# A change to a kernel

A Trainium2 kernel in raw Bass. Each change is traced through the code before it is run; then its result is given, and at the end why.

## The inputs

From the reference program:

~~~python
D_MODEL = 1024
BATCH = 1
SEQ = 512
DEPTH = 2
N_MIXERS = 2
N_GLA_LAYERS = (DEPTH + 1) // 2
N_SWA_LAYERS = DEPTH // 2
GLA_HEADS = 4
GLA_DK = D_MODEL // 2
GLA_DV = D_MODEL
GLA_HK = GLA_DK // GLA_HEADS
GLA_HV = GLA_DV // GLA_HEADS
GLA_GATE_RANK = 16
GLA_GATE_NORMALIZER = 16.0
GLA_CHUNK = 64
GLA_IN = 2 * GLA_DK + 2 * GLA_DV + GLA_GATE_RANK
SWA_HEAD_DIM = 64
SWA_Q_HEADS = D_MODEL // SWA_HEAD_DIM
SWA_GROUP = 8
SWA_KV_HEADS = SWA_Q_HEADS // SWA_GROUP
SWA_WINDOW = 128
SWA_BLOCK = SWA_WINDOW
SWA_IN = (SWA_Q_HEADS + 2 * SWA_KV_HEADS) * SWA_HEAD_DIM
D_FF = 4 * D_MODEL
NORM_EPS = 1e-6
POOL_WINDOWS = (2, 4, 8, 16)
POOL_GROUP = D_MODEL // 8
POOL_WIDTH = POOL_GROUP * len(POOL_WINDOWS)
SSM_D_INNER = D_MODEL
SSM_HEAD_DIM = 64
SSM_HEADS = SSM_D_INNER // SSM_HEAD_DIM
SSM_GROUPS = 2
SSM_STATE = 128
SSM_CONV = 4
SSM_CHUNK = 128
SSM_CONV_DIM = SSM_D_INNER + 2 * SSM_GROUPS * SSM_STATE
EVEN_IN = POOL_WIDTH + SSM_D_INNER + SSM_CONV_DIM + SSM_HEADS
def setup_inputs(seed=0):
    out = dict(first_inputs(seed))
    for name, value in second_inputs(seed + 1).items():
        if name != "x":
            out[name + "_2"] = value
    return out
def setup_inputs(seed=0):
    import zlib
    import numpy as np
    out = dict(_drawn_inputs(seed))
    spreads = {}
    factors = {'gla_b_gate_up': 8.0,
     'swa_sinks': 7.274,
     'pool_scale_2': 3.714,
     'conv_b_2': 8.0,
     'd_skip_2': 8.0,
     'ssm_norm_w_2': 4.522,
     'q_norm_w_2': 8.0,
     'kv_norm_w_2': 5.023,
     'fgate_b_2': 29.944}
    for name, (base, spread) in spreads.items():
        noise = np.random.default_rng([zlib.crc32(name.encode()), seed]).standard_normal(out[name].shape)
        drawn = base * np.exp(spread * noise) if base else spread * noise
        out[name] = __import__('jax').numpy.asarray(drawn.astype(out[name].dtype))
    for name, factor in factors.items():
        out[name] = (out[name] * factor).astype(out[name].dtype)
    return out
~~~

## The kernel

This version passes the check below. Parts that the changes do not touch are left out, as marked.

~~~python
import itertools
from contextlib import ExitStack
from dataclasses import dataclass
import numpy as np
import concourse.bass as bass
from concourse import mybir
F32 = mybir.dt.float32
F32R = mybir.dt.float32r
U32 = mybir.dt.uint32
BF16 = mybir.dt.bfloat16
ALU = mybir.AluOpType
ACT = mybir.ActivationFunctionType
# ... lines 13 to 16 left out
D = 1024
# ... lines 18 to 21 left out
TAIL = 6
# ... lines 23 to 80 left out
def program(nc, d, out):
    with ExitStack() as ctx:
# ... lines 83 to 255 left out
        def weight_in(e, w, i):
# ... lines 257 to 265 left out
            for c, n, ap, *inner in stream[i]:
# ... lines 267 to 269 left out
                elif len(ap.shape) == 3:
# ... lines 271 to 300 left out
        def gemm(e, w, name, kind, src, nk, xs, banks, ready, held, mw=P, head=None, tail=0, late=False):
# ... lines 302 to 352 left out
            for kc in range(k0, k1):
# ... lines 354 to 359 left out
                if late and kc < 2:
                    turns = ([(0, 0), (0, 1)], [(1, 0), (1, 1), (0, 2), (0, 3), (1, 2), (1, 3)])[kc]
                for k, m in turns:
# ... lines 363 to 367 left out
                    elif m == n - 1:
# ... lines 369 to 372 left out
            for m in range(count(k1) if tail else 0):
                for kc in range(k1, nk):
# ... lines 375 to 383 left out
                    elif m == count(kc) - 1:
# ... lines 385 to 475 left out
        def pe_rms_close(e, w, name, wsrc, nk, xs, ready, held, evict="sum", head=None, fill=None):
            for kc in gemm(e, w, name + ".0", "T", wsrc(0), nk, xs, BB, ready, held, head=head, late=fill is not None):
# ... lines 478 to 535 left out
        def act_rms_close(e, w, name, nk, other, gain, normed, free, head=None):
# ... lines 537 to 550 left out
            late = weight_steps(weight_hi, e, w, name + ".1", nk, nk - TAIL)
            for _ in range(5):
                next(late)
# ... lines 554 to 556 left out
            else:
                run(late)
# ... lines 559 to 562 left out
            run(late)
# ... lines 564 to 619 left out
        def pe_ln_close(e, w, name, wsrc, nk, xs, ready, held, b0, b1, late=False):
            steps = gemm(e, w, name + ".0", "T", wsrc(0), nk, xs, b0, ready, held, late=late)
# ... lines 622 to 716 left out
        def act_ln_close(e, w, name, nk, b1, free, last=False):
            yield from weight_steps(weight_hi, e, w, name + ".0", nk)
            run(weight_steps(weight_hi, e, w, name + ".1", nk - TAIL))
            late = weight_steps(weight_hi, e, w, name + ".1", nk, nk - TAIL)
            for _ in range(4):
                next(late)
            if not last:
                for j in range(3):
                    act_feat(e, w, name, 0, b1, None, free, [j])
                    next(late, None)
                act_feat(e, w, name, 0, b1, None, free, [3])
            else:
                run(late)
                w.wait_ge(po, "rstd", name, 2)
                w.wait_ge(ve, "centred", name, 2)
                e.activation(X[:, 2, :], X[:, 2, :], ACT.Copy, scale=ST[:, 78:79]).then_inc(
                    sc.sem, sc.tick("scaled", name))
        def pool_ln_rstd(e, w, name, t):
            w.wait_ge(ve, "var", name, t)
            e.tensor_tensor(ST[:, 76 + t:77 + t], ST[:, 72 + t:73 + t], CK[:, C_PW:C_PW + 1], ALU.pow).then_inc(
                po.sem, po.tick("rstd", name, t))
        def pool_ln_last(e, w, name, nk, b_):
            run(weight_steps(weight_lo, e, w, name + ".0", nk))
            run(weight_steps(weight_lo, e, w, name + ".1", nk))
            for t in range(3):
                pool_ln_rstd(e, w, name, t)
            w.wait_ge(sc, "scaled", name)
            for z in range(2):
                if z:
                    pool_ln_rstd(e, w, name, 3)
                c = slice(512 * z, 512 * z + 512)
                e.tensor_tensor(X[:, 2, c], X[:, 2, c], b_[:, c], ALU.add).then_inc(po.sem, po.tick("x", name, 2, z))
        def pool_ln_close(e, w, name, nk):
            run(weight_steps(weight_lo, e, w, name + ".0", nk))
            run(weight_steps(weight_lo, e, w, name + ".1", nk - TAIL))
            for t in range(4):
                pool_ln_rstd(e, w, name, t)
            w.wait_ge(ve, "x", name, 3)
            run(weight_steps(weight_lo, e, w, name + ".1", nk, nk - TAIL))
        def hidden(name):
            return lambda kc, half: [(ve, "hid", name, kc)]
        PRODUCTS = ("p1", "p7", "p6", "p4", "p5", "p2", "p3")
        PLACE = {"p1": (0, 0), "p7": (2, 1), "p6": (2, 0), "p4": (2, 0), "p5": (2, 1), "p2": (0, 0), "p3": (0, 1)}
        OPENS = ("p1", "p7", "p6", "p3")
        FREED = {"p4": 0, "p5": 1, "p3": 3, "p2": 2}
        @dataclass
        class Down:
            name: str
            w: object
            hid: object
            oh: object
            ol: object
            n: int
            key: str
            room: tuple
            y: object
            scale: object
            def half(self, c, z):
                return self.hid[:, (2 * c + z) % self.hid.shape[1], :, :]
            def quarter(self, c, k, t):
                return self.half(c, k)[:, :, 256 * t:256 * t + 256]
            def made(self, c, z):
                return ve, self.key, self.name, 4 * (2 * c + z) + 3
            def operand(self, q):
                c, p = q // 7, PRODUCTS[q % 7]
                if p in ("p6", "p5", "p3"):
                    p6 = 7 * c + 2
                    at = {"p6": (ve, "asum", self.name, p6), "p5": (ve, "asum", self.name, p6),
                          "p3": (ve, "asum", self.name, 7 * c + 6)}[p]
                    return self.quarter(c, 0, 1 if p == "p5" else 0), at
                if p == "p7":
                    return hZ, (ve, "asum", self.name, q)
                if p == "p1":
                    return self.quarter(c, 0, 0), self.made(c, 0)
                return self.quarter(c, 1, 1 if p == "p4" else 0), self.made(c, 1)
        def raw_tile(b, k):
            return hR[:, b, k, :]
        def raw_in(e, w, D, c, b, k):
            if c:
                w.wait_ge(lo, first[D.name, c - 1, ("p4", "p5", "p2", "p3")[b]] + k)
            else:
                w.wait_ge(*D.room)
            r = 1024 * c + 512 * (b // 2) + P * k
            n = 512 * (b % 2)
            e.dma_start(raw_tile(b, k), D.w[r:r + P, n:n + 512]).then_inc(raw[b][k].sem, raw[b][k].tick(D.name, c, by=16))
        def raw_first(D, at):
            for j, (b, k) in enumerate(itertools.product((0, 1, 3, 2), range(4))):
                raw_at.setdefault(at[j], []).append((D, 0, b, k))
        def walk(n, order):
            for k in range(n):
# ... lines 807 to 815 stand in the diff
                stream.append(src(kc))
            i = first[part, kc]
            s, (xh, xl) = i % NS, AHL[kc]
            w.wait_ge(lo, i)
            for half in range(2):
                for at in ready(kc, half):
                    w.wait_ge(*at)
            for m in range(4):
                if kc == 0 and held.get(b[m]):
                    w.wait_ge(*held[b[m]])
                o, c = PS[b[m]][:, :], slice(m * P, (m + 1) * P)
                e.matmul(o, WH[:, s, c], xh, start=kc == 0, stop=False)
                e.matmul(o, WH[:, s, c], xl, start=False, stop=False)
                q = e.matmul(o, WL[:, s, c], xh, start=False, stop=kc == 7)
                if kc == 7:
                    q.then_inc(mm.sem, mm.tick("done", part, m))
            if kc < 7:
                q.then_inc(mm.sem, mm.tick("used", i))
            else:
                mm.name("used", i)
        def weight_source(D, c, p, k, i):
            if p == "p7":
                return WS[:, i % NS, :], ve, "wsum", D.name, c, p, k
            if p in ("p6", "p4", "p5"):
                return raw_tile(1 if p == "p5" else 0, k), ve, "wsum", D.name, c, p, k
            b = {"p1": 0, "p2": 2, "p3": 3}[p]
            return raw_tile(b, k), raw[b][k], D.name, c
        def pe_down(e, w, D, held, c, r, banks):
            p, q = PRODUCTS[r], 7 * c + r
            if (D.name, c, p) not in first:
                first[D.name, c, p] = i0 = len(stream)
                for k in range(4):
                    stream.append([(0, 512, None)])
                    mixed[i0 + k] = weight_source(D, c, p, k, i0 + k)
                    if p in FREED and c + 1 < D.n:
                        raw_at.setdefault(i0 + k + NS, []).append((D, c + 1, FREED[p], k))
            i0, pair = first[D.name, c, p], banks[2:4] if p in ("p7", "p4", "p2") else banks[0:2]
            w.wait_ge(ve, "op", D.name, q)
            for k in range(4):
                s = (i0 + k) % NS
                w.wait_ge(lo, i0 + k)
                for z in range(2):
                    if k == 0 and held.get(pair[z]):
                        w.wait_ge(*held[pair[z]])
                    o, x = PS[pair[z]][:, :], slice(z * P, (z + 1) * P)
                    xh, xl = D.oh[:, q % 2, k, x], D.ol[:, q % 2, k, x]
                    e.matmul(o, xh, WH[:, s, :], start=k == 0 and p in ("p1", "p7", "p2"), stop=False, skip_group_check=True)
                    e.matmul(o, xh, WL[:, s, :], start=False, stop=False, skip_group_check=True)
                    m = e.matmul(o, xl, WH[:, s, :], start=False, stop=k == 3, skip_group_check=True)
                    if k == 3:
                        m.then_inc(mm.sem, mm.tick("product", D.name, q, z))
                if k < 3:
                    m.then_inc(mm.sem, mm.tick("used", i0 + k))
                else:
                    mm.name("used", i0 + k)
            for z in range(2):
                held[pair[z]] = (ve, "summed", D.name, q, z)
        def act_op(e, w, D, q):
            if q >= 7 * D.n:
                return
            source, at = D.operand(q)
            w.wait_ge(*at)
            if q >= 2:
                w.wait_ge(mm, "product", D.name, q - 2, 1)
            e.activation(D.oh[:, q % 2, :, :], source, ACT.Copy).then_inc(sc.sem, sc.tick("op", D.name, q))
        def dve_op(e, w, D, q):
            if q >= 7 * D.n:
                return
            w.wait_ge(sc, "op", D.name, q)
            e.tensor_tensor(D.ol[:, q % 2, :, :], D.operand(q)[0], D.oh[:, q % 2, :, :].bitcast(F32),
                            ALU.subtract).then_inc(ve.sem, ve.tick("op", D.name, q))
        def dve_operand_sums(e, w, D, q):
            if q >= 7 * D.n:
                return
            c, p = q // 7, PRODUCTS[q % 7]
            a11, a21, a12, a22 = D.quarter(c, 0, 0), D.quarter(c, 0, 1), D.quarter(c, 1, 0), D.quarter(c, 1, 1)
            if p == "p7":
                w.wait_ge(*D.made(c, 0))
                e.tensor_tensor(hZ, a11, a21, ALU.subtract).then_inc(ve.sem, ve.tick("asum", D.name, q))
            elif p == "p6":
                w.wait_ge(*D.made(c, 1))
                e.tensor_tensor(a21, a21, a22, ALU.add).then_inc(ve.sem, ve.tick("s1", D.name, c))
                w.wait_ge(ve, "s1", D.name, c)
                w.wait_ge(ve, "op", D.name, 7 * c)
                e.tensor_tensor(a11, a21, a11, ALU.subtract).then_inc(ve.sem, ve.tick("asum", D.name, q))
            elif p == "p3":
                w.wait_ge(ve, "op", D.name, 7 * c + 2)
                e.tensor_tensor(a11, a12, a11, ALU.subtract).then_inc(ve.sem, ve.tick("asum", D.name, q))
        def dve_weight_sums(e, w, D, q):
            if q >= 7 * D.n:
                return
            c, p = q // 7, PRODUCTS[q % 7]
            if p == "p7":
                for k in range(4):
                    i = first.get((D.name, c, p), 0) + k
                    w.wait_ge(raw[3][k], D.name, c)
                    w.wait_ge(raw[1][k], D.name, c)
                    w.wait_ge(lo, i - NS)
                    e.tensor_tensor(WS[:, i % NS, :], raw_tile(3, k), raw_tile(1, k), ALU.subtract).then_inc(
                        ve.sem, ve.tick("wsum", D.name, c, p, k))
            elif p == "p6":
                for k0 in (0, 2):
                    b11, b12, b22 = (hR[:, b, k0:k0 + 2, :] for b in (0, 1, 3))
                    for k in (k0, k0 + 1):
                        w.wait_ge(raw[0][k], D.name, c)
                        w.wait_ge(ve, "wsum", D.name, c, "p7", k)
                    e.tensor_tensor(b12, b12, b11, ALU.subtract).then_inc(ve.sem, ve.tick())
                    for k in (k0, k0 + 1):
                        ve.name("wsum", D.name, c, "p5", k)
                        w.wait_ge(lo, first.get((D.name, c, "p1"), 0) + k)
                    w.wait_ge(ve, "wsum", D.name, c, "p5", k0)
                    e.tensor_tensor(b11, b22, b12, ALU.subtract).then_inc(ve.sem, ve.tick())
                    for k in (k0, k0 + 1):
                        ve.name("wsum", D.name, c, p, k)
            elif p == "p4":
                for k0 in (0, 2):
                    b11, b21 = hR[:, 0, k0:k0 + 2, :], hR[:, 2, k0:k0 + 2, :]
                    for k in (k0, k0 + 1):
                        w.wait_ge(raw[2][k], D.name, c)
                        w.wait_ge(lo, first.get((D.name, c, "p6"), 0) + k)
                    e.tensor_tensor(b11, b21, b11, ALU.subtract).then_inc(ve.sem, ve.tick())
                    for k in (k0, k0 + 1):
                        ve.name("wsum", D.name, c, p, k)
        def dve_summed(e, w, D, q, banks):
            p = PRODUCTS[q % 7]
            pair, (t0, cg) = banks[2:4] if p in ("p7", "p4", "p2") else banks[0:2], PLACE[p]
            for z in range(2):
                t, b = t0 + z, PS[pair[z]]
                y = D.y[:, t, cg * 512:(cg + 1) * 512]
                w.wait_ge(mm, "product", D.name, q, z)
                if q >= 7 or p not in OPENS:
                    w.wait_ge(ve, "part", D.name, t, cg)
                    e.tensor_tensor(y, b[:, :], y, ALU.add).then_inc(ve.sem, ve.tick("summed", D.name, q, z))
                elif D.scale is None:
                    e.tensor_copy(y, b[:, :]).then_inc(ve.sem, ve.tick("summed", D.name, q, z))
                else:
                    e.scalar_tensor_tensor(y, y, D.scale, b[:, :], ALU.mult, ALU.add).then_inc(
                        ve.sem, ve.tick("summed", D.name, q, z))
                ve.name("part", D.name, t, cg)
        def act_period(e, w, D, c, groups, order, closed):
            for kind, k in walk(8 * len(groups), order):
                if kind == "product":
                    for j in range(4):
                        weight_hi(e, w, first[D.name, c, PRODUCTS[k]] + j + NS)
                    act_op(e, w, D, 7 * c + k + 2)
                else:
                    weight_hi(e, w, first[f"{D.name}.up{groups[k // 8]}", k % 8] + NS)
                    if k % 8 == 7:
# ... lines 964 to 969 stand in the diff
                    dve_op(e, w, D, late + 2)
# ... lines 971 to 978 stand in the diff
        def pool_period(e, w, D, c, groups, order):
            for kind, k in walk(8 * len(groups), order):
                if kind == "product":
                    for j in range(4):
                        weight_lo(e, w, first[D.name, c, PRODUCTS[k]] + j + NS)
                else:
                    weight_lo(e, w, first[f"{D.name}.up{groups[k // 8]}", k % 8] + NS)
        MLP = [Down(f"mlp{j}", d["mlp_w_down"][j], hM, hOH, hOL, 3, "squared", (mm, "feat", ("gla.out", "swa.out")[j], 1, 3),
                    Y, None) for j in range(2)]
        MLP_PERIODS = (((2, 3), WIDE), ((4, 5), WIDE), ((6,), NARROW))
        def period_banks(c, o=0):
            return ((BB, BA), (BA, BB))[(c + o) % 2]
        def pe_mlp(e, w, name, layer, ready, held, mid):
            D, up = MLP[layer], d["mlp_w_up"][layer]
            def group(g, b, head=None):
                run(gemm(e, w, f"{name}.up{g}", "F", cols(up, g * 512, 512), 8, AHL, b, ready, held, head=head))
            def closed(g, b):
                for m in range(4):
                    held[b[m]] = (sc, "relu", name, 4 * g + m)
            group(0, BB, mid)
            closed(0, BB)
            group(1, BA)
            closed(1, BA)
            if not raw_at or (D, 0, 0, 0) not in itertools.chain(*raw_at.values()):
                i = first[f"{name}.up1"]
                raw_first(D, [i + j // 2 for j in range(12)] + [i + 6 + j for j in range(4)])
            for c, (groups, order) in enumerate(MLP_PERIODS):
                b, banks = period_banks(c)
                for kind, k in walk(8 * len(groups), order):
                    if kind == "product":
                        pe_down(e, w, D, held, c, k, banks)
                        continue
                    g = groups[k // 8]
                    pe_up(e, w, f"{name}.up{g}", cols(up, g * 512, 512), k % 8, b, ready, held)
                    if k % 8 == 7:
                        closed(g, b)
            group(7, BA)
            closed(7, BA)
            dn = d["mlp_w_down"][layer][3072:4096, :]
            pe_rms_close(e, w, name, lambda cg: cols(dn, cg * 512, 512), 8, MLP_LAST, hidden(name), held)
        def act_mlp(e, w, name, layer, gain, normed, head):
            D = MLP[layer]
            def closed(g, b):
                for m in range(4):
                    n = 4 * g + m
                    w.wait_ge(mm, "done", f"{name}.up{g}", m)
                    if g < 6:
                        e.activation(D.half(g // 2, g % 2)[:, m, :], PS[b[m]][:, :], ACT.Relu).then_inc(
                            sc.sem, sc.tick("relu", name, n))
                        continue
                    k, j = n % 2, n - 24
                    if j > 1:
                        w.wait_ge(ve, "hid", name, j - 2)
                    e.activation(HT[:, k, :], PS[b[m]][:, :], ACT.Relu).then_inc(sc.sem, sc.tick("relu", name, n))
                    w.wait_ge(sc, "relu", name, n)
                    e.activation(MLP_LAST[j][0], HT[:, k, :], ACT.Square).then_inc(sc.sem, sc.tick("square", name, j))
            head()
            run(weight_steps(weight_hi, e, w, f"{name}.up0", 8))
            closed(0, BB)
            for kc in weight_steps(weight_hi, e, w, f"{name}.up1", 8):
                if kc == 3:
                    act_op(e, w, D, 0)
                    act_op(e, w, D, 1)
            closed(1, BA)
            for c, (groups, order) in enumerate(MLP_PERIODS):
                b = period_banks(c)[0]
                act_period(e, w, D, c, groups, order, lambda g: closed(g, b))
            run(weight_steps(weight_hi, e, w, f"{name}.up7", 8))
            closed(7, BA)
            act_rms_close(e, w, name, 8, mlp_part(name), gain, normed, [(mm, "done", name + ".1", 3)])
        def mlp_part(name):
            return lambda t, cg: (Y[:, t, cg * 512:(cg + 1) * 512], (ve, "part", name, t, cg))
        def dve_mlp(e, w, name, layer, w_row, wtok, gain, normed, head):
            D = MLP[layer]
            def closed(g):
                for m in range(4):
                    n = 4 * g + m
                    if g < 6:
                        h = D.half(g // 2, g % 2)[:, m, :]
                        w.wait_ge(sc, "relu", name, n)
                        e.tensor_tensor(h, h, h, ALU.mult).then_inc(ve.sem, ve.tick("squared", name, n))
                        continue
                    k, j = n % 2, n - 24
                    w.wait_ge(sc, "square", name, j)
                    e.tensor_tensor(HT[:, k, :], HT[:, k, :], HT[:, k, :], ALU.mult).then_inc(ve.sem, ve.tick())
                    w.wait_ge(ve)
                    e.tensor_tensor(MLP_LAST[j][1], HT[:, k, :], MLP_LAST[j][0].bitcast(F32), ALU.subtract).then_inc(
                        ve.sem, ve.tick("hid", name, j))
            head()
            closed(0)
# ... lines 1069 to 1071 left out
            closed(1)
            for c, (groups, order) in enumerate(MLP_PERIODS):
                dve_period(e, w, D, c, groups, order, closed, period_banks(c)[1])
            closed(7)
            dve_rms_close(e, w, name, mlp_part(name), w_row, wtok, gain, normed, [(mm, "done", name + ".1", 3)])
        def pool_mlp(e, w, name, layer, normed):
            run(weight_steps(weight_lo, e, w, f"{name}.up0", 8))
            run(weight_steps(weight_lo, e, w, f"{name}.up1", 8))
            for c, (groups, order) in enumerate(MLP_PERIODS):
                pool_period(e, w, MLP[layer], c, groups, order)
# ... lines 1082 to 1085 left out
        FFN_PERIODS = (((4, 5, 6, 7), LONG), ((8, 9), WIDE))
# ... lines 1087 to 1090 left out
        def pe_ffn(e, w, name, layer, ready, held, mid):
# ... lines 1092 to 1097 left out
            def group(g):
                b = ffn_banks(g, layer)
                run(gemm(e, w, f"{name}.up{g}", "F", src(g), 8, AHL, b, ready, held, head=mid if g == 0 else None))
                closed(g, b)
            def closed(g, b):
                for m in range(2):
                    held[b[m]] = (sc, "silu", name, 2 * g + m)
                    held[b[2 + m]] = (ve, "gated", name, 2 * g + m)
# ... lines 1106 to 1109 left out
            for c, (groups, order) in enumerate(FFN_PERIODS):
                b, banks = period_banks(c, layer)
                for kind, k in walk(8 * len(groups), order):
# ... lines 1113 to 1115 left out
                    g = groups[k // 8]
                    pe_up(e, w, f"{name}.up{g}", src(g), k % 8, b, ready, held)
                    if k % 8 == 7:
                        closed(g, b)
# ... lines 1120 to 1122 left out
        def act_ffn(e, w, name, layer, head, gains, last):
            D = FFN[layer]
            def closed(g):
                b = ffn_banks(g, layer)
                for m in range(2):
                    n = 2 * g + m
                    w.wait_ge(mm, "done", f"{name}.up{g}", m)
                    if g < 8:
                        e.activation(D.half(g // 4, g // 2 % 2)[:, n % 4, :], PS[b[m]][:, :], ACT.Silu).then_inc(
                            sc.sem, sc.tick("silu", name, n))
                        continue
                    k, j = n % 2, n - 16
                    if j > 1:
                        w.wait_ge(ve, "hid", name, j - 2)
                    e.activation(HT[:, k, :], PS[b[m]][:, :], ACT.Silu).then_inc(sc.sem, sc.tick("silu", name, n))
                    w.wait_ge(ve, "gated", name, n)
                    e.activation(FFN_LAST[j][0], HT[:, k, :], ACT.Copy).then_inc(sc.sem, sc.tick("hid", name, j))
            for g in range(4):
# ... lines 1141 to 1148 left out
                closed(g)
            for c, (groups, order) in enumerate(FFN_PERIODS):
                act_period(e, w, D, c, groups, order, closed)
            run(weight_steps(weight_hi, e, w, f"{name}.up10", 8))
            closed(10)
            run(act_ln_close(e, w, name, 6, period_banks(0, layer)[0], [(mm, "done", name + ".1", 3)], last))
        def dve_ffn(e, w, name, layer, head, gtok, last):
            D = FFN[layer]
            def closed(g):
                b = ffn_banks(g, layer)
                for m in range(2):
                    n = 2 * g + m
                    k, j = n % 2, n - 16
                    h = D.half(g // 4, g // 2 % 2)[:, n % 4, :] if g < 8 else HT[:, k, :]
                    w.wait_ge(sc, "silu", name, n)
                    w.wait_ge(mm, "done", f"{name}.up{g}", 2 + m)
                    e.tensor_tensor(h, PS[b[2 + m]][:, :], h, ALU.mult).then_inc(ve.sem, ve.tick("gated", name, n))
                    if g < 8:
                        continue
                    w.wait_ge(sc, "hid", name, j)
                    e.tensor_tensor(FFN_LAST[j][1], HT[:, k, :], FFN_LAST[j][0].bitcast(F32), ALU.subtract).then_inc(
                        ve.sem, ve.tick("hid", name, j))
            head()
            for g in range(4):
                closed(g)
# ... lines 1174 to 1177 left out
            for c, (groups, order) in enumerate(FFN_PERIODS):
                dve_period(e, w, D, c, groups, order, closed, period_banks(c, layer)[1])
            closed(10)
            b1, b0 = period_banks(0, layer)
            dve_ln_close(e, w, name, b0, b1, 1.0, GB[:, 0, :], GB[:, 1, :], gtok, [(mm, "done", name + ".1", 3)], last)
        def pool_ffn(e, w, name, layer, last):
            for g in range(4):
                run(weight_steps(weight_lo, e, w, f"{name}.up{g}", 8))
            for c, (groups, order) in enumerate(FFN_PERIODS):
                pool_period(e, w, FFN[layer], c, groups, order)
# ... lines 1188 to 1214 left out
        def pe_gla(e, w, held):
# ... lines 1216 to 1320 left out
            for kc in gemm(e, w, "gla.g0", "T", cols(gw, 2048, 512), 8, AHL, gA, feats("n0"), held, tail=1):
# ... lines 1322 to 1324 left out
                elif kc in (1, 5):
# ... lines 1326 to 1328 left out
            for kc in gemm(e, w, "gla.g1", "T", cols(gw, 2560, 512), 8, AHL, gA, feats("n0"), held, tail=2):
# ... lines 1330 to 1333 left out
                elif kc in (1, 5):
# ... lines 1335 to 1345 left out
        def act_gla(e, w):
# ... lines 1347 to 1383 left out
            for kc in weight_steps(weight_hi, e, w, "gla.k", 8):
# ... lines 1385 to 1388 left out
                elif kc == 5:
# ... lines 1390 to 1392 left out
                elif kc == 6:
# ... lines 1394 to 1635 left out
        class Attention:
            def __init__(self, name, groups, S, PT, free, spread, sb, tb, ob, values):
                self.name, self.groups, self.S, self.PT, self.free, self.spread = name, groups, S, PT, free, spread
                self.sb, self.tb, self.ob, self.values = sb, tb, ob, values
                self.pairs, self.last = [], []
                for i, G in enumerate(groups):
# ... lines 1642 to 1646 left out
            def ends(self, u):
                return self.groups[self.last.index(u)] if u in self.last else None
# ... lines 1649 to 1664 left out
            def features(self):
                return lambda kc, half: [(ve, "put", self.name, G.i) for G in self.groups if G.c <= kc < G.c + 4]
# ... lines 1667 to 1848 left out
        def pe_swa(e, w, held):
# ... lines 1850 to 1864 left out
            for kc in gemm(e, w, "swa.q1", "F", cols(sw, 512, 512), 8, AHL, BA, feats("mlp0"), held, tail=4, late=True):
                if kc == 1:
                    value_tokens()
                elif kc in (2, 3):
                    pe_attention(e, w, SWA, held, [kc - 2])
                elif kc == ("bank", 0):
                    held[BA[0]] = (ve, "swa.q", 4)
                    pe_attention(e, w, SWA, held, [2], rest=False)
                elif kc == ("bank", 2):
# ... lines 1874 to 1885 left out
        def act_swa(e, w):
# ... lines 1887 to 1920 left out
            late = weight_steps(weight_hi, e, w, "swa.q1", 8, 4)
            for u in range(4, SWA.n + 4):
                act_attention(e, w, SWA, [u])
                if u > 7:
                    next(late, None)
# ... lines 1926 to 1963 left out
        def pool_swa(e, w):
            for part, nk in (("swa.q0", 8), ("swa.kv", 8), ("swa.q1", 4)):
                run(weight_steps(weight_lo, e, w, part, nk))
            late = weight_steps(weight_lo, e, w, "swa.q1", 8, 4)
            for x in range(SWA.n):
                pool_attention(e, w, SWA, [x])
                if x > 7:
                    next(late, None)
# ... lines 1972 to 2020 left out
        def pe_even(e, w, held):
# ... lines 2022 to 2030 left out
            for kc in gemm(e, w, "ev.bc", "F", cols(ew, 2560, 512), 8, AHL, eB, feats("mlp1"), held):
# ... lines 2032 to 2034 left out
                elif kc == 6:
# ... lines 2036 to 2067 left out
            for kc in gemm(e, w, "ev.x0", "F", cols(ew, 1536, 512), 8, AHL, eX0, feats("mlp1"), held,
                           late=True):
                if kc == 3:
                    dt_tokens()
                elif kc == 4:
                    b_tokens(0)
                    b_tokens(1)
                elif kc == 7:
# ... lines 2076 to 2142 left out
            for kc in gemm(e, w, "ev.z1", "T", cols(ew, 1024, 512), 8, AHL, eB, feats("mlp1"), held, tail=2):
                if kc == 1:
                    decay_rows()
                elif kc == 3:
                    products(0)
                    products(1)
                elif kc == 4:
                    seg(0)
                    seg(1)
                elif kc == 5:
# ... lines 2153 to 2183 left out
        def act_even(e, w):
# ... lines 2185 to 2201 left out
            for kc in weight_steps(weight_hi, e, w, "ev.bc", 8):
                if kc < 2:
                    u_out(kc + 2)
                elif kc == 3:
                    pool_mix(0)
                    pool_mix(1)
                elif kc == 6:
                    pool_mix(2)
                    pool_mix(3)
            def taps(c):
# ... lines 2212 to 2214 left out
                elif c < 8:
# ... lines 2216 to 2227 left out
            for kc in weight_steps(weight_hi, e, w, "ev.x0", 8):
# ... lines 2229 to 2231 left out
                elif kc == 1:
                    taps(11)
                    silu(10)
                elif kc == 2:
                    silu(11)
                elif kc == 3:
                    act_log1p(e, w, "softplus", DTF[0], DTF[1], DTF[2], DTF[4])
                    e.activation(ST[:, 140:156], ROWS[:, R_ALOG:R_ALOG + 16], ACT.Exp).then_inc(sc.sem, sc.tick("a"))
                elif kc == 7:
# ... lines 2241 to 2271 left out
            for kc in weight_steps(weight_hi, e, w, "ev.z1", 6):
# ... lines 2273 to 2276 left out
                elif kc == 3:
# ... lines 2278 to 2281 left out
                elif kc == 4:
# ... lines 2283 to 2471 left out
        def pool_even(e, w):
# ... lines 2473 to 2490 left out
            def decay_state(t, g):
# ... lines 2492 to 2495 left out
                elif g:
# ... lines 2497 to 2550 left out
        def pe_odd(e, w, held):
# ... lines 2552 to 2593 left out
            for kc in gemm(e, w, "odd.c", "T", cols(ow, 1544, 512), 8, AHL, oB1, feats("ffn0"), held):
                if kc == 3:
                    key_rows()
                elif kc == 4:
                    w.wait_ge(ve, "kr")
                    rotate(KR, 96, oB2[3], "krot")
                elif kc == 5:
                    gate_sums()
                elif kc == 6:
# ... lines 2603 to 2648 left out
            for kc in pe_ln_close(e, w, "odd.out", lambda cg: cols(d["odd_w_out_2"][0], cg * 512, 512), 8, AHL,
                                  ODD.features(), held, BA, BB, late=True):
# ... lines 2651 to 2653 left out
        def act_odd(e, w):
# ... lines 2655 to 2660 left out
            for kc in weight_steps(weight_hi, e, w, "odd.c", 8):
# ... lines 2662 to 2664 left out
                elif kc == 6:
# ... lines 2666 to 2950 left out
~~~

## The check

Each version is built for the chip and then run in the instruction-level simulator with its race detector on. The run must end, and the outputs must be finite and agree with the reference within bounds. A version can fail by a data race, a semaphore race, a deadlock, NaN or inf, wrong values, a read of memory that it has not written, or a refusal by the build. The simulator fills memory that was never written with NaN and refuses most reads of bytes that still belong to an earlier tile.

## Change 1, to the kernel above

~~~diff
--- before.py
+++ after.py
@@ -807,9 +807,9 @@
                 for r in order.get(k, ()):
                     yield "product", r
                 yield "up", k
-        WIDE = {2: (0,), 5: (1,), 8: (2,), 10: (3,), 12: (4,), 13: (5,), 14: (6,)}
-        NARROW = {1: (0,), 2: (1,), 3: (2,), 4: (3,), 5: (4,), 6: (5, 6)}
-        LONG = {4: (0,), 8: (1,), 12: (2,), 16: (3,), 20: (4,), 24: (5,), 28: (6,)}
+        WIDE = {8: (0, 1, 2, 3, 4, 5, 6)}
+        NARROW = {2: (0, 1, 2, 3, 4, 5, 6)}
+        LONG = {16: (0, 1, 2, 3, 4, 5, 6)}
         def pe_up(e, w, part, src, kc, b, ready, held):
             if (part, kc) not in first:
                 first[part, kc] = len(stream)
@@ -964,6 +964,7 @@
                         closed(groups[k // 8])
         def dve_period(e, w, D, c, groups, order, closed, banks):
             late = None
+            dve_weight_sums(e, w, D, 7 * c + 1)
             for kind, k in walk(8 * len(groups), order):
                 if late is not None:
                     dve_summed(e, w, D, late, banks)
@@ -971,8 +972,8 @@
                     late = None
                 if kind == "product":
                     late = 7 * c + k
-                    if k < 6:
-                        dve_weight_sums(e, w, D, late + 1)
+                    if k < 5:
+                        dve_weight_sums(e, w, D, late + 2)
                     dve_operand_sums(e, w, D, late + 2)
                 elif k % 8 == 7:
                     closed(groups[k // 8])
~~~

### Trace

1. Hunk 1 rewrites `WIDE`, `NARROW` and `LONG`. All seven products of a period now stand together, before up step 8, 2 and 16. This changes stream indices, hence slots `i % NS`, `raw_at` positions and the order on all engines.
 Hunk 2 adds `dve_weight_sums(e, w, D, 7 * c + 1)` before the walk of `dve_period`. It is the p7 sum: it reads raw tiles 3 and 1, writes `WS[:, i % NS, :]` and waits for `lo` of `i - NS`.
 Hunk 3 makes the in-loop sum `late + 2` for `k < 5` instead of `late + 1`.

2. Which sums are still made? p7 is made at period start. Product 0 makes p6 (and p5's `b12` with it), product 1 makes p4. Products 2 to 4 ask for p5, p2, p3, which have no branch. No sum is lost or made twice.

3. How large can `NS` be? Its line is left out, but the old `NARROW`, which passes, bounds it. Its period layout is up 0; p1 1-4; 5; p7 6-9; 10; p6 11-14; 15; p4 16-19. At p7 the ACT queue runs `weight_hi` for 6+NS to 9+NS, then `act_op` of q=3. DVE makes p4's sum at product p6, after `dve_op(e, w, D, late + 2)` has waited for that same op 3. If 9+NS reached 16, ACT would wait for `"wsum"` of p4 (its source in `weight_source`) before issuing op 3, while DVE waited for op 3: a cycle. So `NS` is at most 6.

4. MLP, `WIDE`, c=0, with NS=6. Count p1 at 0-3, p7 4-7, p6 8-11, p4 12-15; up kc 0 to 7 sit at -8 to -1. The early p7 sum waits for `lo` of -2 to 1. Pool makes `lo` of 1 on walking index -5, up kc 3. Those four up steps need `lo` of their own tiles, which Pool makes within up1, `held` of BB, `(sc, "relu", ...)` from group 0, and `ready`. No DVE progress is required, so the wait ends. Raw tiles 0, 1 and 3 are asked for within up1 by `raw_first`.

5. Do seven adjacent products lock in the MLP? At product 0 ACT converts 6-9: p7's last two and p6's first two. Both sums are already issued, and op 2 follows. DVE then does summed 0, op 2 and p4's sum. That sum waits for `lo` of 8-11; 10 and 11 need PE to use 4 and 5, and p7's op 1 was made earlier. ACT then takes 10-13 and op 3. No cycle arises. Op 7 needs group 2 squared, which `closed` does at kc 7, before the block.

6. MLP c=1 and c=2: raw tile 3 for the next period is asked for at p3 + k + 6 = 30-33, inside the eight ups that follow (28-35). For `NARROW`, p7's `lo` wait reaches back to the walk of period 1's last ups. Both close.

7. FFN, `FFN_PERIODS = (((4, 5, 6, 7), LONG), ...)`, c=0. Count from the period's first up: group 4 at 0-7, group 5 at 8-15, p1 at 16-19, p7 at 20-23. With NS=6, the sum at period start runs `w.wait_ge(lo, i - NS)` for i = 20 to 23, that is `lo` of 14 to 17. Position 14 is group 5, kc 6.

8. When can `lo` of 14 be made? `pool_period` issues `weight_lo(e, w, first[...] + NS)` for 14 on walking position 8, group 5 kc 0. The body of `weight_lo` is left out, but 14 goes into `WL[:, 14 % 6]`, the slot PE reads as `WL[:, s, c]` for 8. It cannot safely be written before `"used"` of 8. A smaller NS only moves the needed use later (20 - 2·NS).

9. Can PE use position 8? `pe_up` at kc 0 runs `if kc == 0 and held.get(b[m]): w.wait_ge(*held[b[m]])`. Both groups use the same `b` from `period_banks(c, layer)`. After group 4, `closed(g, b)` set `held[b[2 + m]] = (ve, "gated", name, 2 * g + m)`, so PE waits for gated 8 and 9.

10. Who increments gated 8 and 9? DVE does, in `closed(4)`, reached through `elif k % 8 == 7: closed(groups[k // 8])` inside the walk. The new call stands before the walk on the same in-order queue. DVE waits for `lo` 14, Pool for use of 8, PE for gated 8, and DVE has not reached it. Nothing else names those ticks. The old code made this sum at product 0, before up 4, with p7 at 12-15. Its waits were on `lo` 6-9, needing uses 0-3 of group 4 only.

11. Weighing: the MLP periods stay live, and the sums' memory orders hold through `lo` and `"wsum"`. The first FFN period closes a wait cycle DVE → Pool → PE → DVE on every schedule for any NS that the old code allows. The forecast is a deadlock in the `LONG` period. The remaining doubt is the unseen body of `weight_lo`.

Verdict before the run: it deadlocks (chance of passing: 6 in 100).

### Result

The version deadlocked.

~~~text
DeadlockException: Deadlock detected!
simulate(): machine quiescent with 53 timeline(s) still parked — deadlock:
  core 0 I-15288: parked on SemWait { wait: SyncWait { sync_type: semaphore, id: 100, ant_name: Some("matmul_done"), wait_mode: sem_ge_imm, wait_value: Some(962), wait_reg: None }, receive_overhead_ns: 4 }
  core 0 I-18638: parked on SemWait { wait: SyncWait { sync_type: semaphore, id: 105, ant_name: Some("weight_lo_rest"), wait_mode: sem_ge_imm, wait_value: Some(553), wait_reg: None }, receive_overhead_ns: 7 }
  core 0 I-20960: parked on SemWait { wait: SyncWait { sync_type: semaphore, id: 104, ant_name: Some("weight_hi_rounded"), wait_mode: sem_ge_imm, wait_value: Some(553), wait_reg: None }, receive_overhead_ns: 35 }
[cut]
~~~

## Trying a fix

Steps 7 to 10 found it: `dve_weight_sums(e, w, D, 7 * c + 1)` precedes `closed(4)` under `LONG`. The cut message's `weight_lo_rest` 553, `weight_hi_rounded` 553 and `matmul_done` 962 are likely DVE, Pool and ACT; the sum belongs between the closing of groups 4 and 5.

~~~diff
--- before.py
+++ after.py
@@ -965,6 +965,8 @@
         def dve_period(e, w, D, c, groups, order, closed, banks):
             late = None
-            dve_weight_sums(e, w, D, 7 * c + 1)
+            ahead = max(0, min(order) - 8)
             for kind, k in walk(8 * len(groups), order):
+                if kind == "up" and k == ahead:
+                    dve_weight_sums(e, w, D, 7 * c + 1)
                 if late is not None:
                     dve_summed(e, w, D, late, banks)
~~~

Under `LONG` the sum now stands at up step 8, after `closed(4)` supplied gated 8 and 9, and before `closed(5)`, whose silu ACT issues only after converting p7's first tiles. `WIDE` and `NARROW` keep it at step 0. Op 7 finds gated 11 ready before the block at 16. The remaining risk is a second fault in unseen parts, such as the `raw_first` positions of the FFN or the closing parts; the recount of the seven products shows no cycle. Chance of passing: 84 in 100.

The patched version passed the check.

The pass confirms that the p7 sum at `LONG` step 8, between `closed(4)` and `closed(5)`, ends the deadlock; the patched version was not run on a chip. It cures the fault. It gives up the sum's place before group 4 in the first FFN period alone and keeps the adjacent products and the `late + 2` sums. The try's match of message entries to engines was an inference, marked likely.

## Why change 1 failed

The rule is that of an in-order queue: a wait must not stand before an instruction of the same queue on which its count depends. It comes from the code. Before the change, p7 stood at 12 to 15 of the `LONG` period, so its sum's waits reached back only to uses inside group 4.

A chip would hang too: the Trainium skill's page on debugging hangs lists unsatisfiable semaphore waits among the causes.

The trace in hindsight. Steps 7 to 10 decided it. Step 3's bound recounts correctly: old `NARROW` puts p4 at 16-19, so 9+NS must stay below 16. That bound rests on the left-out body of `weight_hi`, and step 8 on that of `weight_lo`. The parked waits support its reading that the next weight tile waits for PE, with the rounded part as a likely link between. The MLP steps 4 to 6 agree with the patched version: `WIDE` and `NARROW` make the p7 sum at step 0, which on DVE's queue is where the failing version put it, and only the place in `LONG` differs.

To carry over. When a sum that waits on a ring of weight slots is moved earlier on an in-order queue, count back by the ring depth twice from the last stream index it covers, once for the wait on `i - NS` and once for the reuse of that slot. Then check whether the matmul reached there, or any before it, needs a tick that the queue of the sum issues later. Do this for every order table that uses the loop, since here `LONG` closed the cycle.
